# A change to a kernel

A Trainium2 kernel in Tile for eight cores. Each change is traced through the code before it is run; then its result is given, and at the end why.

## The inputs

From the reference program:

~~~python
D_MODEL = 1024
BATCH = 1
SEQ = 512
DEPTH = 1
CHUNK = 64
D_BRANCH = D_MODEL // 2
D_CONV = D_BRANCH
CONV_WIDTH = 3
D_RWKV = D_BRANCH
RWKV_HEAD_DIM = 64
RWKV_HEADS = D_RWKV // RWKV_HEAD_DIM
DECAY_LORA = 64
AICL_LORA = 64
GATE_LORA = 128
MEM_LEN = 256
MEM_HEADS = 4
D_MEM = D_BRANCH
MEM_HEAD_DIM = D_MEM // MEM_HEADS
N_BRANCH = 3
D_IN_PROJ = 3 * D_CONV + 3 * D_RWKV + D_MEM
N_GROUPS = 8
EXPERTS_PER_GROUP = 8
N_EXPERTS = N_GROUPS * EXPERTS_PER_GROUP
TOP_K = 2
D_EXPERT = 512
ROUTE_BLOCK = 128
NORM_EPS = 1e-6
GN_EPS = 64e-5
kernel_name = "hybrid_conv_rwkv7_memxattn_hmoe_block"
~~~

The reference program's inputs, by name, type and shape, before any split over the cores:

~~~text
x: bfloat16 [1, 512, 1024]
mem: bfloat16 [1, 256, 1024]
g_mix: bfloat16 [1, 1024]
g_mem: bfloat16 [1, 1024]
w_in: bfloat16 [1, 1024, 3584]
conv_w: bfloat16 [1, 512, 3]
mu_rkv: bfloat16 [1, 3, 512]
mu_wag: bfloat16 [1, 3, 1024]
w_lora1: bfloat16 [1, 1024, 64]
w_lora2: bfloat16 [1, 64, 512]
w0: bfloat16 [1, 512]
a_lora1: bfloat16 [1, 1024, 64]
a_lora2: bfloat16 [1, 64, 512]
a0: bfloat16 [1, 512]
g_lora1: bfloat16 [1, 1024, 128]
g_lora2: bfloat16 [1, 128, 512]
k_k: bfloat16 [1, 512]
k_a: bfloat16 [1, 512]
r_k: bfloat16 [1, 8, 64]
ln_x_w: bfloat16 [1, 512]
ln_x_b: bfloat16 [1, 512]
w_kv_mem: bfloat16 [1, 1024, 1024]
w_branch: bfloat16 [1, 3, 512, 1024]
w_gate: bfloat16 [1, 1024, 3072]
b_gate: bfloat16 [1, 3072]
w_o: bfloat16 [1, 1024, 1024]
g_ffn: bfloat16 [1, 1024]
w_router_group: bfloat16 [1, 1024, 8]
b_router_group: bfloat16 [1, 8]
w_router_expert: bfloat16 [1, 1024, 64]
b_router_expert: bfloat16 [1, 64]
w_exp_gate: bfloat16 [1, 64, 1024, 512]
w_exp_up: bfloat16 [1, 64, 1024, 512]
w_exp_down: bfloat16 [1, 64, 512, 1024]
g_final: bfloat16 [1024]
~~~

## The kernel

This version passes the check below. Parts that the changes do not touch are left out, as marked.

~~~python
import numpy as np
import ml_dtypes
import concourse.bass as bass
import concourse.tile as tile
from concourse import mybir
F32 = mybir.dt.float32
BF = mybir.dt.bfloat16
F16 = mybir.dt.float16
U32 = mybir.dt.uint32
I32 = mybir.dt.int32
ALU = mybir.AluOpType
ACTF = mybir.ActivationFunctionType
AX = mybir.AxisListType
GRP = [list(range(8))]
ALL8 = ("core_a", "core_b", "hbm")
CAP = 48
NS = 8 * CAP
NF = 11
NFF = 4
EOFF = [0, 8, 16, 24, 32, 40, 124, 136, 144, 159, 167.25, 56, 64, 90, 98, 106, 114, 48, 82] + [0, 8, 16, 24, 32]
KDEC = float(np.exp(-0.5))
def input_shard_spec():
    return {
        "w_lora1": (None, None, ALL8),
        "a_lora1": (None, None, ALL8),
        "g_lora1": (None, None, ALL8),
        "w_lora2": (None, None, ALL8),
        "a_lora2": (None, None, ALL8),
        "g_lora2": (None, None, ALL8),
        "w0": (None, ALL8),
        "a0": (None, ALL8),
        "k_k": (None, ALL8),
        "k_a": (None, ALL8),
        "ln_x_w": (None, ALL8),
        "ln_x_b": (None, ALL8),
        "mu_rkv": (None, None, ALL8),
        "r_k": (None, ALL8, None),
        "conv_w": (None, ALL8, None),
        "w_branch": (None, None, None, ALL8),
        "w_exp_gate": (None, ALL8, None, None),
        "w_exp_up": (None, ALL8, None, None),
        "w_exp_down": (None, ALL8, None, None),
    }
def _const_f32():
    s = np.arange(128)[:, None] % 64
    t = np.arange(64)[None, :]
    ident = np.eye(128)
    mu_s = s < t
    mu_i = s <= t
    ml = s > t
    iota = np.broadcast_to(np.arange(128)[None, :], (128, 128))
    cent = np.concatenate([np.eye(64) - 1.0 / 64, np.zeros((64, 64))])
    return np.concatenate([ident, mu_s, mu_i, ml, iota, cent], axis=1).astype(np.float32)
def _const_bf():
    p = np.arange(128)
    u = (p[:, None] < p[None, :]).astype(np.float32)
    ones = np.ones((128, 128), np.float32)
    return np.concatenate([np.eye(128), u, ones], axis=1).astype(ml_dtypes.bfloat16)
class InOrder:
    def __init__(self, tc, eng, dma=False):
        self.tc, self.eng, self.dma = tc, eng, dma
    def __getattr__(self, name):
        f = getattr(self.eng, name)
        def call(*a, **k):
            r = f(*a, **k)
            if self.dma or "dma_start" not in name:
                self.tc.keep_in_program_order(r)
            return r
        return call
def kernel(tc, ins, outs, dbg=None):
    nc = tc.nc
    V, A, T, P = InOrder(tc, nc.vector), InOrder(tc, nc.scalar), InOrder(tc, nc.tensor), InOrder(tc, nc.gpsimd)
    SP = InOrder(tc, nc.sync, True)
    out = outs[0]
    pid = nc.sync.partition_id()
    hv = {}
    def tap(name, ap):
        if dbg is not None and name in dbg:
            SP.dma_start(out=dbg[name], in_=ap)
    cf_d = nc.inline_tensor(_const_f32(), name="cst_f32")
    cb_d = nc.inline_tensor(_const_bf(), name="cst_bf")
    row = np.zeros((8, 12), np.float32)
    for c in range(8):
        row[c, 0:8] = c * 8 + np.arange(8) + 1
        row[c, 8] = c
    row_d = nc.inline_tensor(row, name="cst_row")
    fa_d = nc.dram_tensor("fa_rows", [1024, 1024], BF)
    from contextlib import ExitStack
    es = ExitStack()
    with es:
        cp = es.enter_context(tc.tile_pool(name="const", bufs=1))
        pp = es.enter_context(tc.psum_pool(name="psum", bufs=8))
        gp = es.enter_context(tc.tile_pool(name="glob", bufs=1))
        bp = es.enter_context(tc.tile_pool(name="big", bufs=1))
        def ps(shape, dt=F32, name="ps"):
            return pp.tile(shape, dt, tag="ps", name=name, bufs=5)
        def pf(shape, dt=F32, name="pf"):
            return pp.tile(shape, dt, tag="pf", name=name, bufs=2)
        def pg1(shape, dt=F32, name="pg"):
            return pp.tile(shape, dt, tag="pg", name=name, bufs=1)
        def at(kb, shape, dt, name):
            return bp.tile(shape, dt, name=name, offset=int(kb * 1024))
        mixes = ExitStack()
        mp = mixes.enter_context(tc.tile_pool(name="mix", bufs=1))
        def mt(shape, dt, name, **kw):
            return mp.tile(shape, dt, name=name, **kw)
        def f5(slot, shape, dt, name):
            return at(136 + 2.0625 * slot, shape, dt, name)
        def ff(shape, dt, name):
            return mp.tile(shape, dt, name=name, tag="ff", bufs=NFF)
        def warm(n, rhs, k):
            pw_ = pg1([128, 512])
            for _ in range(n):
                T.matmul(pw_[:, 0:rhs.shape[1]], identb[0:k, :], rhs, start=True, stop=True)
        wu = at(0, [128, 512], BF, "wu")
        V.memset(wu[:], 0.0)
        pwu = pf([128, 512])
        for _ in range(9):
            T.matmul(pwu[:], wu[:, 0:128], wu[:], start=True, stop=True)
        cb = cp.tile([128, 384], BF, name="cb")
        A.dma_start(out=cb[:], in_=cb_d[:])
        identb = cb[:, 0:128]
        ustrict = cb[:, 128:256]
        onesb = cb[:, 256:384]
        x_sb = at(106, [128, 4, 1024], BF, "x_sb")
        xv = ins["x"][0].rearrange("(tt p) d -> p tt d", p=128)
        SP.dma_start(out=x_sb[:, 0, :], in_=xv[:, 0, :])
        SP.dma_start(out=x_sb[:, 1, :], in_=xv[:, 1, :])
        SP.dma_start(out=x_sb[:, 2, :], in_=xv[:, 2, :])
        SP.dma_start(out=x_sb[:, 3, :], in_=xv[:, 3, :])
        gm = mt([128, 8], BF, "gm")
        A.dma_start(out=gm[:], in_=ins["g_mix"][0].rearrange("(p k) -> p k", k=8))
        muw = mt([128, 3, 8], BF, "muw")
        A.dma_start(out=muw[:], in_=ins["mu_wag"][0].rearrange("i (p k) -> p i k", k=8))
        l1 = mt([128, 8, 32], BF, "l1")
        P.dma_start(out=l1[:, :, 0:8], in_=ins["w_lora1"][0].rearrange("(p k) c -> p k c", k=8))
        P.dma_start(out=l1[:, :, 8:16], in_=ins["a_lora1"][0].rearrange("(p k) c -> p k c", k=8))
        P.dma_start(out=l1[:, :, 16:32], in_=ins["g_lora1"][0].rearrange("(p k) c -> p k c", k=8))
        cf = cp.tile([128, 512], F32, name="cf")
        ident = cf[:, 0:128]
        maskMQ = cf[:, 128:256]
        maskL = cf[:, 256:320]
        iota = cf[:, 320:448]
        cent = cf[0:64, 448:512]
        w_in = at(122, [128, 8, 256], BF, "w_in")
        w_inb = at(126, [128, 8, 256], BF, "w_inb")
        wv = ins["w_in"][0].rearrange("(p k) c -> p k c", k=8)
        def load_win(i):
            blk = [3, 4, 5, 0, 1, 2][i]
            w = w_inb if i >= 4 else w_in
            SP.dma_start(out=w[:, :, 64 * (i % 4):64 * (i % 4) + 64], in_=wv[:, :, bass.ds(pid * 64 + 512 * blk, 64)])
        hq = (pid // 2) * 128
        rmask = f5(6, [64, 512], F32, "rmask")
        small = mt([128, 16], BF, "small")
        V.memset(small[:], 0.0)
        vec = lambda ap: ap.rearrange("(p o) -> p o", o=1)
        load_win(0)
        load_win(1)
        mus = mt([64, 3], BF, "mus")
        SP.dma_start(out=mus[:], in_=ins["mu_rkv"][0].rearrange("i c -> c i"))
        SP.dma_start(out=small[64:128, 0:1], in_=vec(ins["k_k"][0]))
        load_win(2)
        load_win(3)
        SP.dma_start(out=small[0:64, 0:1], in_=vec(ins["w0"][0]))
        SP.dma_start(out=small[0:64, 1:2], in_=vec(ins["a0"][0]))
        SP.dma_start(out=small[0:64, 8:9], in_=vec(ins["k_a"][0]))
        l2 = mt([64, 2, 64], BF, "l2")
        SP.dma_start(out=l2[:, 0, :], in_=ins["w_lora2"][0])
        SP.dma_start(out=l2[:, 1, :], in_=ins["a_lora2"][0])
        mem_sb = at(90, [128, 2, 1024], BF, "mem_sb")
        w_kv = at(84, [128, 8, 256], BF, "w_kv")
        SP.dma_start(out=mem_sb[:], in_=ins["mem"][0].rearrange("(t p) d -> p t d", p=128))
        gmm = mt([128, 8], BF, "gmm")
        SP.dma_start(out=gmm[:], in_=ins["g_mem"][0].rearrange("(p k) -> p k", k=8))
        kvv = ins["w_kv_mem"][0].rearrange("(p k) c -> p k c", k=8)
        SP.dma_start(out=w_kv[:, :, 0:128], in_=kvv[:, :, bass.ds(hq, 128)])
        SP.dma_start(out=w_kv[:, :, 128:256], in_=kvv[:, :, bass.ds(hq + 512, 128)])
        P.memset(rmask[:], 1.0)
        P.memset(rmask[:].rearrange("p (c t) -> p c t", t=64)[:, :, 0:1], 0.0)
        gl2 = mt([128, 64], BF, "gl2")
        P.dma_start(out=gl2[:], in_=ins["g_lora2"][0])
        P.dma_start(out=small[0:64, 4:5], in_=vec(ins["r_k"][0, 0]))
        P.dma_start(out=small[0:64, 5:8], in_=ins["conv_w"][0])
        w_rt = gp.tile([128, 8, 72], BF, name="w_rt")
        b_rt = gp.tile([64, 72], BF, name="b_rt")
        gff = gp.tile([128, 8], BF, name="gff")
        gfin = gp.tile([128, 1024], BF, name="gfin")
        crow = gp.tile([128, 12], F32, name="crow")
        exw = {}
        pend = [(e, m) for e in range(8) for m in range(3)]
        def gate(w, g):
            w0_ = w[0:1]
            while len(w0_.shape) > 2:
                w0_ = w0_[:, 0]
            P.tensor_copy(w0_[:, 0:1], g)
        def load_experts(n, g=None):
            for i in range(n):
                if not pend:
                    return
                e, m = pend.pop(0)
                w = at(EOFF[3 * e + m], [128, 4, 1024] if m == 2 else [128, 8, 512], BF, f"wx{e}{m}")
                if g is not None:
                    gate(w, g)
                if m < 2:
                    SP.dma_start(out=w[:], in_=ins["w_exp_up" if m else "w_exp_gate"][0, e].rearrange("(p k) f -> p k f", k=8))
                else:
                    SP.dma_start(out=w[:], in_=ins["w_exp_down"][0, e].rearrange("(k p) f -> p k f", p=128))
                exw[e, m] = w
        mhalf = cp.tile([128, 8], F32, name="mhalf")
        V.memset(mhalf[:], -0.5)
        def rsq(o, i):
            n, f = o.shape
            P.tensor_tensor(o, i, mhalf[0:n, 0:f], op=ALU.pow)
        xT = at(114, [128, 8, 512], BF, "xT")
        ssq = mt([128, 4], F32, "ssq")
        rst = mt([128, 4], F32, "rst")
        rsth = mt([128, 2, 4], BF, "rsth")
        l1s = at(130, [128, 8, 128], BF, "l1s")
        pmg = mt([128, 2, 3, 8], F32, "pmg")
        gmf = mt([128, 8], F32, "gmf")
        V.tensor_copy(gmf[:], gm[:])
        gmb3 = gmf[:].unsqueeze(1).to_broadcast([128, 3, 8])
        V.tensor_tensor(pmg[:, 1, :, :], muw[:], gmb3, op=ALU.mult)
        V.tensor_tensor(pmg[:, 0, :, :], gmb3, pmg[:, 1, :, :], op=ALU.subtract)
        l1t = f5(2, [128, 8, 64], F32, "l1t")
        for i, (c0, c1) in enumerate([(0, 8), (8, 16), (16, 32)]):
            w = c1 - c0
            for q in range(2):
                P.tensor_tensor(l1t[:, :, 32 * q + c0:32 * q + c1], l1[:, :, c0:c1],
                                pmg[:, q, i, :].unsqueeze(2).to_broadcast([128, 8, w]), op=ALU.mult)
        for tt in range(4):
# ... lines 232 to 244 left out
        def gx_h(kt):
            A.mul(gxh[:, kt, :], xT[:, kt, :], gmf[:, kt:kt + 1])
        def gx_l(eng, kt):
            if eng is P:
                gxt = f5(7 + kt % 2, [128, 512], F32, "gxt")
                P.tensor_tensor(gxt[:], xT[:, kt, :], gmf[:, kt:kt + 1].to_broadcast([128, 512]), op=ALU.mult)
                P.tensor_tensor(gxl[:, kt, :], gxt[:], gxh[:, kt, :], op=ALU.subtract)
                return
            eng.scalar_tensor_tensor(gxl[:, kt, :], xT[:, kt, :], gmf[:, kt:kt + 1], gxh[:, kt, :], op0=ALU.mult, op1=ALU.subtract)
# ... lines 254 to 259 left out
        def bcast_rows(o, hl, n):
            for tt in range(o.shape[1] // 128):
                for h in range(2):
                    T.matmul(o[:, tt * 128:(tt + 1) * 128], hl[:, h, tt:tt + 1].to_broadcast([128, n]), identb, start=(h == 0), stop=(h == 1))
        pl = ps([128, 512])
        for kt in range(8):
            T.matmul(pl[:], l1s[:, kt, :], xT[:, kt, :], start=(kt == 0), stop=(kt == 7))
            if kt == 1:
                bcast_rows(pbc[:], rsth, 128)
        rbc = mt([128, 512], F32, "rbc")
        A.copy(rbc[:], pbc[:])
        gx_l(V, 1)
        ls = f5(0, [128, 513], F32, "ls")
        V.memset(ls[:, 0:1], 0.0)
        V.tensor_tensor(ls[:, 1:513], pl[:], rbc[:], op=ALU.mult)
        lp = f5(1, [32, 512], F32, "lp")
        lq = f5(2, [32, 512], F32, "lq")
# ... lines 277 to 286 left out
        P.tensor_copy(gmmf[:], gmm[:])
        def wk_split(k0):
            k_ = slice(k0, k0 + 2)
            t_ = slice(k0 % 4, k0 % 4 + 2)
            P.tensor_tensor(wkt[:, t_, :], w_kv[:, k_, :], gmmf[:, k_].unsqueeze(2).to_broadcast([128, 2, 256]), op=ALU.mult)
            P.tensor_copy(wkh[:, k_, :], wkt[:, t_, :])
            P.tensor_tensor(w_kv[:, k_, :], wkt[:, t_, :], wkh[:, k_, :], op=ALU.subtract)
# ... lines 294 to 302 left out
        for kt in (2, 3, 6, 7):
            gx_l(V, kt)
        def mm8(o, wfn, lo, ks=range(8), cols=slice(0, 512)):
            src = gxl if lo else gxh
            for kt in ks:
                T.matmul(o, wfn(kt), src[:, kt, cols], start=(kt == 0 and not lo), stop=(lo and kt == 7))
        mx = at(98, [128, 8, 256], BF, "mx")
        mss = mt([128, 2], F32, "mss")
        mssh = mt([128, 2, 4], BF, "mssh")
        def f_msq(tt):
            junk = ff([128, 1024], BF, "junkm")
            A.activation(junk[:], mem_sb[:, tt, :], ACTF.Square, accum_out=mss[:, tt:tt + 1])
        def f_mt(kg):
            pt = pf([128, 2, 256], BF)
            for ki in range(2):
                kt = 2 * kg + ki
                for tt in range(2):
                    T.transpose(pt[:, ki, tt * 128:(tt + 1) * 128], mem_sb[:, tt, :].rearrange("t (p k) -> t p k", k=8)[:, :, kt], identb)
            A.copy(mx[:, 2 * kg:2 * kg + 2, :], pt[:])
        g1t = mt([1, 1], F32, "g1t")
        P.tensor_copy(g1t[:], lw[0:1, 0:1])
        g1 = g1t[:]
        gate(w_inb, g1)
        load_win(4)
        load_win(5)
        SP.dma_start(out=w_inb[:, :, 128:256], in_=wv[:, :, bass.ds(hq + 3072, 128)])
        SP.dma_start(out=cf[:], in_=cf_d[:])
        w_br = at(78, [128, 3, 4, 128], BF, "w_br")
        w_gt = at(72, [128, 8, 3, 128], BF, "w_gt")
        lnwb = mt([128, 2, 64], BF, "lnwb")
        SP.dma_start(out=lnwb[:, 0, :], in_=ins["ln_x_w"][0].partition_broadcast(128))
        SP.dma_start(out=lnwb[:, 1, :], in_=ins["ln_x_b"][0].partition_broadcast(128))
        gtv = ins["w_gate"][0].rearrange("(p k) (n c) -> p k n c", k=8, n=3)
        gate(w_gt, g1)
        for n in range(3):
            SP.dma_start(out=w_gt[:, :, n, :], in_=gtv[:, :, n, bass.ds(pid * 128, 128)])
        bgt = mt([128, 3], BF, "bgt")
        bgv = ins["b_gate"][0].rearrange("(n c) -> c n", n=3)
        SP.dma_start(out=bgt[:], in_=bgv[bass.ds(pid * 128, 128), :])
        gate(w_br, g1)
        for n in range(3):
            SP.dma_start(out=w_br[:, n, :, :], in_=ins["w_branch"][0, n].rearrange("(k p) c -> p k c" if n == 2 else "(p k) c -> p k c", p=128))
        load_experts(6, g1)
        SP.dma_start(out=crow[:], in_=row_d[:][bass.ds(pid, 1), :].rearrange("o c -> (o c)").partition_broadcast(128))
        SP.dma_start(out=w_rt[:, :, 0:8], in_=ins["w_router_group"][0].rearrange("(p k) c -> p k c", k=8))
        SP.dma_start(out=w_rt[:, :, 8:72], in_=ins["w_router_expert"][0].rearrange("(p k) c -> p k c", k=8))
        SP.dma_start(out=b_rt[:, 0:8], in_=ins["b_router_group"][0].partition_broadcast(64))
        SP.dma_start(out=b_rt[:, 8:72], in_=ins["b_router_expert"][0].partition_broadcast(64))
        SP.dma_start(out=gff[:], in_=ins["g_ffn"][0].rearrange("(p k) -> p k", k=8))
        SP.dma_start(out=gfin[:], in_=ins["g_final"][:].partition_broadcast(128))
        w_os = [None, None]
        wov = ins["w_o"][0].rearrange("(k p) c -> p k c", p=128)
        def load_wo(i, kb, g=None):
            t_ = w_os[i] = at(kb, [128, 4, 1024], BF, f"w_o{i}")
            if g is not None:
                gate(t_, g)
            SP.dma_start(out=t_[:], in_=wov[:, 4 * i:4 * i + 4, :])
        load_wo(1, 48, g1)
        wk_split(0)
        wk_split(2)
        f_msq(0)
        f_msq(1)
        def f_mss():
            V.tensor_scalar(mss[:], mss[:], 1.0 / 1024, 1e-6, op0=ALU.mult, op1=ALU.add)
            rsq(mss[:], mss[:])
            P.tensor_copy(mssh[:, 0, 0:2], mss[:])
            P.tensor_tensor(mssh[:, 1, 0:2], mss[:], mssh[:, 0, 0:2], op=ALU.subtract)
        mbc = mt([128, 256], F32, "mbc")
        kT = at(174.25, [128, 256], F32, "kT")
        vm = at(134, [128, 2, 128], F32, "vm")
        pkv = [None] * 3
        def f_mbc():
            pmb = pf([128, 256])
            bcast_rows(pmb[:], mssh, 128)
            A.copy(mbc[:], pmb[:])
        def f_k(h):
            if h == 0:
                pkv[0] = pf([128, 256])
            w = (wkh, w_kv)[h]
            for kt in range(8):
                T.matmul(pkv[0][:], w[:, kt, 0:128], mx[:, kt, :], start=(h == 0 and kt == 0), stop=(h == 1 and kt == 7))
        def f_v(tt):
            if tt == 0:
                pkv[1] = pf([128, 2, 128])
            pvm = pkv[1][:, tt, :]
            for kt in range(8):
                for h, w in enumerate((wkh, w_kv)):
                    T.matmul(pvm, mx[:, kt, tt * 128:(tt + 1) * 128], w[:, kt, 128:256], start=(h == 0 and kt == 0), stop=(h == 1 and kt == 7))
        def f_kv():
            V.tensor_tensor(kT[:], pkv[0][:], mbc[:], op=ALU.mult)
            for tt in range(2):
                V.tensor_scalar(vm[:, tt, :], pkv[1][:, tt, :], mss[:, tt:tt + 1], None, op0=ALU.mult)
        sm = mt([128, 16], F32, "sm")
        V.tensor_copy(small[64:128, 2:3], mus[:, 1:2])
        V.tensor_copy(small[0:64, 2:3], mus[:, 0:1])
        V.tensor_copy(small[0:64, 3:4], mus[:, 2:3])
        V.tensor_copy(sm[:, 0:9], small[:, 0:9])
        V.tensor_scalar(sm[:, 9:11], sm[:, 2:4], -1.0, 1.0, op0=ALU.mult, op1=ALU.add)
        V.tensor_scalar(sm[:, 11:13], sm[:, 0:2], 0.5, None, op0=ALU.mult)
        V.tensor_scalar(sm[:, 13:14], sm[:, 8:9], 0.5, None, op0=ALU.mult)
        V.tensor_scalar(sm[:, 14:15], sm[:, 8:9], -0.5, 1.0, op0=ALU.mult, op1=ALU.add)
        l2f = mt([64, 2, 64], F32, "l2f")
        V.tensor_copy(l2f[:], l2[:])
        ones1 = mt([128, 1], F32, "ones1")
        V.memset(ones1[:], 1.0)
        RK = f5(0, [128, 513], F32, "RK")
        VB = at(159, [128, 513], F32, "VB")
        V.memset(RK[:, 0:1], 0.0)
        V.memset(VB[:, 0:1], 0.0)
        p1 = ps([128, 512])
        p2 = ps([128, 512])
        w1 = lambda kt: w_in[:, kt, 0:128]
        w2 = lambda kt: w_in[:, kt, 128:256]
        mm8(p1[:], w1, False)
        mm8(p2[:], w2, False)
        wth = f5(10, [64, 512], F32, "wth")
        A.activation(wth[:], lw[:], ACTF.Tanh)
        mm8(p1[:], w1, True, (0, 1, 4, 5, 2, 3, 6, 7))
        for kg in range(4):
            f_mt(kg)
        pw = ps([64, 512])
        T.matmul(pw[:], l2f[:, 0, :], wth[:], start=True, stop=True)
        pa = ps([64, 512])
        T.matmul(pa[:], l2f[:, 1, :], la[:], start=True, stop=True)
        mm8(p2[:], w2, True)
        V.tensor_tensor(RK[:, 1:513], p1[:], rbc[:], op=ALU.mult)
        rk0 = f5(7, [128, 512], F32, "rk0")
        A.mul(rk0[:], RK[:, 1:513], sm[:, 9:10])
        V.scalar_tensor_tensor(rk0[:], RK[:, 0:512], sm[:, 2:3], rk0[:], op0=ALU.mult, op1=ALU.add)
        rr = rk0[0:64, :]
        kk0 = rk0[64:128, :]
        kkr = f5(2, [128, 512], F32, "kkr")
        A.mul(kkr[64:128, :], kk0, sm[64:128, 0:1])
        logw = f5(1, [64, 512], F32, "logw")
        A.activation(logw[:], pw[:], ACTF.Tanh, bias=sm[0:64, 11:12], scale=0.5)
        V.tensor_scalar(logw[:], logw[:], -0.5 * KDEC, -0.5 * KDEC, op0=ALU.mult, op1=ALU.add)
        LL = ff([64, 512], F32, "LL")
        V.tensor_tensor_scan(LL[:], rmask[:], logw[:], 0.0, op0=ALU.mult, op1=ALU.add)
        ksq = f5(8, [128, 512], F32, "ksq")
        A.activation(ksq[64:128, :], kkr[64:128, :], ACTF.Square)
        ath = f5(10, [64, 512], F32, "ath")
        A.activation(ath[:], pa[:], ACTF.Tanh, bias=sm[0:64, 12:13], scale=0.5)
        pk = ps([128, 4])
        for tt in range(4):
            T.matmul(pk[:, tt:tt + 1], ksq[64:128, tt * 128:(tt + 1) * 128], ones1[64:128, :], start=True, stop=True)
        V.tensor_tensor(VB[:, 1:513], p2[:], rbc[:], op=ALU.mult)
        vv = f5(9, [64, 512], F32, "vv")
        A.mul(vv[:], VB[0:64, 1:513], sm[0:64, 10:11])
        kss = mt([128, 4], F32, "kss")
        kssh = mt([128, 2, 4], BF, "kssh")
        V.tensor_scalar(kss[:], pk[:], 1e-24, None, op0=ALU.max)
        rsq(kss[:], kss[:])
        wk_split(4)
        wk_split(6)
        f_mss()
        p3 = pg1([128, 512])
        w3 = lambda kt: w_inb[:, kt, 0:128]
        mm8(p3[:], w3, False)
        p4 = pf([128, 256])
        w4 = lambda kt: w_inb[:, kt, 128:256]
        v8 = lambda ap: ap.rearrange("p (c t) -> p c t", t=64)
        eL = mt([64, 8, 65], F32, "eL")
        V.memset(eL[:, :, 0:1], 1.0)
        A.activation(eL[:, :, 1:65], v8(LL[:]), ACTF.Exp)
        eN = f5(3, [64, 512], F32, "eN")
        A.activation(eN[:], LL[:], ACTF.Exp, scale=-1.0)
        kfac = f5(4, [64, 512], F32, "kfac")
        V.tensor_scalar(kfac[:], ath[:], sm[0:64, 13:14], sm[0:64, 14:15], op0=ALU.mult, op1=ALU.add)
        kt_ = f5(1, [64, 512], F32, "kt_")
        V.tensor_tensor(kt_[:], kk0, kfac[:], op=ALU.mult)
        V.tensor_copy(kssh[:, 0, :], kss[:])
        V.tensor_tensor(kssh[:, 1, :], kss[:], kssh[:, 0, :], op=ALU.subtract)
        pkb = ps([64, 512])
        bcast_rows(pkb[:], kssh, 64)
        mm8(p3[:], w3, True)
        def f_p4(i):
            mm8(p4[:], w4, i >= 2, range(4 * (i % 2), 4 * (i % 2) + 4), bass.ds(hv["T"], 256))
        kkn = f5(8, [64, 512], F32, "kkn")
        V.tensor_tensor(kkn[:], kkr[64:128, :], pkb[:], op=ALU.mult)
        bb = f5(0, [64, 512], F32, "bb")
        V.scalar_tensor_tensor(bb[:], ath[:], 1.0, kkn[:], op0=ALU.add, op1=ALU.mult)
        AR = at(167.25, [64, 4, 2, 128], F32, "AR")
        be = at(161.25, [64, 512], F32, "be")
        ka = at(163.25, [64, 512], F32, "ka")
        h4 = lambda ap: ap.rearrange("p (t h c) -> p t h c", h=2, c=64)
        e4 = eL[:].rearrange("p (t h) c -> p t h c", h=2)
        a4 = AR[:].rearrange("p t a (h c) -> p t a h c", h=2)
        V.tensor_tensor(ka[:], kt_[:], eN[:], op=ALU.mult)
        V.tensor_tensor(a4[:, :, 1], h4(rr), e4[:, :, :, 1:65], op=ALU.mult)
        V.scalar_tensor_tensor(vv[:], VB[0:64, 0:512], sm[0:64, 3:4], vv[:], op0=ALU.mult, op1=ALU.add)
        def ar_half(j0):
            js = slice(j0, j0 + 2)
            ts = slice(j0 * 128, j0 * 128 + 256)
            V.scalar_tensor_tensor(a4[:, js, 0], h4(kkn[:])[:, js], -1.0, e4[:, js, :, 0:64], op0=ALU.mult, op1=ALU.mult)
            V.scalar_tensor_tensor(be[:, ts], bb[:, ts], 0.5, eN[:, ts], op0=ALU.mult, op1=ALU.mult)
        ar_half(0)
        hv["T"] = (nc.tensor.partition_id() % 2) * 256
        ar_half(2)
        hv["V"] = (nc.vector.partition_id() % 2) * 256
        def split(name, src):
            yh = ff([src.shape[0], 2, src.shape[1]], BF, f"yh_{name}")
            A.copy(yh[:, 0, :], src)
            V.tensor_tensor(yh[:, 1, :], src, yh[:, 0, :], op=ALU.subtract)
            return yh
        def send_branch(name, yh, off, nk=4):
            ya = at(off, [128, nk, 2, 2048 // nk], BF, f"ya_{name}")
            st_ = ExitStack()
            cc = st_.enter_context(tc.collective(replica_groups=GRP, shared_outs=[ya[:]], sems=1))
            (s,) = cc.sems
            cc.remote_dma_broadcast_einops(ya[:].rearrange("p k h f -> p k (h f)"), yh[:].rearrange("p h f -> p (h f)"),
                                           remote_sem=s, repeat="R p f -> S (R p) f" if nk == 4 else "R p f -> S p R f", strict_dest=False)
            def finish():
                cc.wait_inc(s, 16, acquire=[ya[:]])
                st_.close()
            return ya, finish
        MNQ = at(106, [128, 4, 2, 2, 64], F32, "MNQ")
        TM = at(171.25, [128, 4, 3, 64], F32, "TM")
        PP = at(110, [128, 4, 128], F32, "PP0")
        Y = at(114, [128, 4, 64], F32, "Y0")
        X0 = at(116, [128, 4, 128], F32, "X0")
        R0 = [slice(0, 64), slice(64, 128)]
        q2s = []
        def tm_half(jj):
            q = ps([128, 2, 3, 64])
            for i, src in enumerate([vv, be, ka]):
                for ji in range(2):
                    j = 2 * jj + ji
                    if i:
                        T.transpose(q[:, ji, i, :], src[:, j * 128:(j + 1) * 128], ident[0:64, 0:64])
                    else:
                        T.matmul(q[:, ji, i, :], src[:, j * 128:(j + 1) * 128], cent, start=True, stop=True)
            A.copy(TM[:, 2 * jj:2 * jj + 2, :, :], q[:])
        def nv(j):
            for h in range(2):
                T.matmul(q2s[j][R0[h], 64:128], MNQ[R0[h], j, 1, 0, :], TM[R0[h], j, 0, :], start=True, stop=True)
            A.copy(X0[:, j, :], q2s[j][:, 0:128])
        def prep(j):
            q = ps([128, 2, 2, 64])
            for m, src in ((1, ka), (0, be)):
                for h in range(2):
                    c = 2 * j + h
                    T.matmul(q[R0[h], m, :, :], src[:, 64 * c:64 * c + 64], AR[:, j, :, 64 * h:64 * h + 64], start=True, stop=True)
            V.tensor_tensor(MNQ[:, j, :, :, :], q[:], maskMQ.rearrange("p (a t) -> p a t", a=2).unsqueeze(1).to_broadcast([128, 2, 2, 64]), op=ALU.mult)
            q = ps([128, 192])
            q2s.append(q)
            for h in range(2):
                c = 2 * j + h
                T.matmul(q[R0[h], 128:192], AR[:, j, 0, 64 * h:64 * h + 64], be[:, 64 * c:64 * c + 64], start=True, stop=True)
            T.transpose(q[:, 0:64], AR[:, j, 0, :], ident[0:64, 0:64])
            V.tensor_tensor(PP[:, j, 0:64], q[:, 128:192], maskL, op=ALU.mult)
            for r0 in R0:
                P.tensor_tensor(Y[r0, j, :], MNQ[r0, j, 0, 0, :], ident[r0, r0], op=ALU.add)
            if j:
                nv(j - 1)
        tm_half(0)
        rk = f5(10, [64, 512], F32, "rk")
        P.tensor_tensor(rk[:], rr, kt_[:], op=ALU.mult)
        f_p4(0)
        prep(0)
        cgu = ff([128, 512], F32, "cgu")
        V.tensor_tensor(cgu[:], p3[:], rbc[:], op=ALU.mult)
        f_p4(1)
        prep(1)
        cu = ff([64, 514], F32, "cu")
        V.memset(cu[:, 0:2], 0.0)
        V.tensor_tensor(cu[:, 2:514], cgu[0:64, :], cgu[64:128, :], op=ALU.mult)
        tm_half(1)
        cv = ff([64, 512], F32, "cv")
        A.mul(cv[:], cu[:, 2:514], sm[0:64, 7:8])
        f_p4(2)
        prep(2)
        V.scalar_tensor_tensor(cv[:], cu[:, 1:513], sm[0:64, 6:7], cv[:], op0=ALU.mult, op1=ALU.add)
        f_p4(3)
        prep(3)
        nv(3)
        sg = f5(6, [128, 512], F32, "sg")
        A.activation(sg[:], lg[:], ACTF.Tanh, scale=0.5)
        from collections import deque
        fills = deque()
        def fill(n=1):
            for _ in range(n):
                if fills:
                    fills.popleft()()
        yac_ = [None]
        def f_conv():
            V.scalar_tensor_tensor(cv[:], cu[:, 0:512], sm[0:64, 5:6], cv[:], op0=ALU.mult, op1=ALU.add)
        def f_conv2():
            V.tensor_tensor(cv[:], cv[:], VB[64:128, 1:513], op=ALU.mult)
            tap("yc", cv[:])
            yhc = split("c", cv[:])
            yac_[0] = send_branch("c", yhc, 90)
        qT = at(165.25, [128, 256], F32, "qT")
        def f_q():
            V.tensor_tensor(qT[:], p4[:], rbc[:, bass.ds(hv["V"], 256)], op=ALU.mult)
        g_t = mt([128, 4, 64], F32, "g_t")
        add_g = mt([128, 4, 64], F32, "add_g")
        lnf = mt([128, 2, 64], F32, "lnf")
        gl2f = mt([128, 64], F32, "gl2f")
        bon = mt([128, 4], F32, "bon")
        ys = mt([128, 4, 64], F32, "ys")
        P.tensor_copy(gl2f[:], gl2[:])
        P.tensor_copy(lnf[:], lnwb[:])
        def f_bonus():
            pb = ps([128, 4])
            for tt in range(4):
                T.matmul(pb[:, tt:tt + 1], rk[:, tt * 128:(tt + 1) * 128], sm[0:64, 4:5], start=True, stop=True)
            V.tensor_copy(bon[:], pb[:])
            pvr = ps([128, 4, 64])
            for j in range(4):
                T.transpose(pvr[:, j, :], vv[:, j * 128:(j + 1) * 128], ident[0:64, 0:64])
            A.copy(ys[:], pvr[:])
            A.activation(sg[:], sg[:], ACTF.Copy, bias=0.5, scale=0.5)
        def f_gt():
            pg = ps([128, 4, 64])
            for tt in range(4):
                T.matmul(pg[:, tt, :], sg[:, tt * 128:(tt + 1) * 128], gl2f[:], start=True, stop=True)
            A.copy(g_t[:], pg[:])
            P.tensor_tensor(add_g[:], ys[:], bon[:].unsqueeze(2).to_broadcast([128, 4, 64]), op=ALU.mult)
            P.tensor_tensor(add_g[:], add_g[:], lnf[:, 1, :].unsqueeze(1).to_broadcast([128, 4, 64]), op=ALU.add)
            P.tensor_tensor(add_g[:], add_g[:], g_t[:], op=ALU.mult)
            P.tensor_tensor(g_t[:], g_t[:], lnf[:, 0, :].unsqueeze(1).to_broadcast([128, 4, 64]), op=ALU.mult)
        SC = 128 ** -0.5
        pT = at(132, [128, 2, 256], F32, "pT")
        mx8 = mt([128, 12], F32, "mx8")
        scs = [None, None]
        pes = [None, None]
        def f_sc(hh):
            sc = scs[hh] = pf([128, 2, 256])
            m2_ = slice(2 * hh, 2 * hh + 2)
            for i in range(2):
                tt = 2 * hh + i
                T.matmul(sc[:, i, :], qT[:, tt * 128:(tt + 1) * 128], kT[:], start=True, stop=True)
            V.tensor_reduce(mx8[:, m2_], sc[:], axis=AX.X, op=ALU.max)
            V.tensor_scalar(mx8[:, m2_], mx8[:, m2_], -SC, None, op0=ALU.mult)
            pe = pes[hh] = ff([128, 2, 256], F32, "pe")
            for i in range(2):
                tt = 2 * hh + i
                A.activation(pe[:, i, :], sc[:, i, :], ACTF.Exp, bias=mx8[:, tt:tt + 1], scale=SC, accum_out=mx8[:, 4 + tt:5 + tt])
        def f_pT(hh):
            pe = pes[hh]
            V.reciprocal(mx8[:, 8 + 2 * hh:10 + 2 * hh], mx8[:, 4 + 2 * hh:6 + 2 * hh])
            for i in range(2):
                tt = 2 * hh + i
                P.tensor_tensor(pe[:, i, :], pe[:, i, :], mx8[:, 8 + tt:9 + tt].to_broadcast([128, 256]), op=ALU.mult)
            def rest():
                ptp = pf([128, 2, 256])
                for i in range(2):
                    for m in range(2):
                        T.transpose(ptp[:, m, i * 128:(i + 1) * 128], pe[:, i, m * 128:(m + 1) * 128], ident)
                A.copy(pT[:, :, hh * 256:(hh + 1) * 256], ptp[:])
            return rest
        rests = [None, None]
        def f_pTa(hh):
            rests[hh] = f_pT(hh)
        def f_pTb(hh):
            rests[hh]()
        yam_ = [None]
        def f_out():
            po = pf([128, 256])
            for m in range(2):
                T.matmul(po[:], vm[:, m, :], pT[:, m, :], start=(m == 0), stop=(m == 1))
            if dbg is not None:
                tap_m = f5(8, [64, 512], F32, "tap_m")
                A.copy(tap_m[:], po[:])
                tap("ym", tap_m[:])
            yhm = split("m", po[:])
            yac_[0][1]()
            yam_[0] = send_branch("m", yhm, 98, 8)
# ... lines 671 to 673 left out
        def f_gate(n, part):
            if part == 0:
                pgt_[0] = (pf if n == 2 else pg1)([128, 512])
            pgt = pgt_[0]
            mm8(pgt[:], lambda kt: w_gt[:, kt, n, :], part >= 2, range(4 * (part % 2), 4 * (part % 2) + 4))
            if part == 3:
                A.copy(gth[:, n, :], pgt[:])
                P.tensor_tensor(gth[:, n, :], gth[:, n, :], rbc[:], op=ALU.mult)
        def f_gtanh(n):
            A.activation(gth[:, n, :], gth[:, n, :], ACTF.Tanh, bias=hb_g[:, n:n + 1], scale=0.5)
        z = mt([128, 512], F32, "z")
        def proj(n, ya, first):
            ppj = pf([128, 512])
            for k in range(8 if n == 2 else 0):
                for h in range(2):
# ... lines 689 to 701 left out
        L = lambda f, *a: fills.append(lambda: f(*a))
# ... lines 703 to 706 left out
        PT = MNQ[:, :, 0, 0, :]
        load_experts(2)
        for lev in range(6):
            PN = at([112, 110][lev % 2], [128, 4, 128], F32, f"PP{lev + 1}")
            YN = at([114, 115][lev % 2], [128, 4, 64], F32, f"Y{lev + 1}") if lev else Y
# ... lines 712 to 732 left out
            PP = PN
            PT = PP[:, :, 64:128]
            Y = YN
        XP = at(112, [128, 4, 128], F32, "XF")
# ... lines 737 to 748 left out
        xh = at(81, [64, 1024], BF, "xh")
        SP.dma_start(out=xh[:], in_=ins["x"][0][bass.ds(pid * 64, 64), :])
        load_experts(2)
        GHS = at(118, [64, 3, 8, 64], F32, "GHS")
# ... lines 753 to 761 left out
        RT = f5(9, [64, 4, 2, 64], F32, "RT")
        pq_ = [None, None]
        def f_rt(h):
            pq = ps([64, 4, 64])
            for j in range(4):
                T.matmul(pq[:, j, :], XP[R0[h], j, 0:64], MNQ[R0[h], j, 0, 1, :], start=True, stop=True)
            V.tensor_tensor(RT[:, :, h, :], pq[:], AR[:, :, 1, 64 * h:64 * h + 64], op=ALU.add)
        def f_py():
            py = ps([128, 4, 64])
            for h in range(2):
                r0 = R0[h]
                for j in range(4):
                    T.matmul(py[r0, j, :], MNQ[r0, j, 0, 1, :], XP[r0, j, 64:128], start=True, stop=False)
                    T.matmul(py[r0, j, :], MNQ[r0, j, 1, 1, :], TM[r0, j, 0, :], start=False, stop=True)
            A.copy(ys[:], py[:])
# ... lines 777 to 780 left out
        S = [None, GHS[:, 1, 0, :]]
# ... lines 782 to 826 left out
        ppr = proj(1, yar, None)
        warm(16, yar[:, 0, 0, :], 128)
        zr_ = z[:].rearrange("p (s t) -> p s t", t=64)
        ztr = f5(8, [128, 512], F32, "ztr")
# ... lines 831 to 845 left out
        gffe = gp.tile([128, 8], F32, name="gffe")
# ... lines 847 to 878 left out
        XA = at(72, [128, 4, 1024], BF, "XA")
        inf = gp.tile([128, 4, 8], F32, name="inf")
# ... lines 881 to 883 left out
        xcc.remote_dma_broadcast_einops(XA[:], hs[:], remote_sem=xs0, repeat="R p f -> S (R p) f", strict_dest=False)
        warm(12, w_os[0][:, 0, 0:512], 128)
        info = mt([64, 8], F32, "info")
        rt8 = mt([64, 8], F32, "rt8")
        ri8 = mt([64, 8], U32, "ri8")
        V.memset(info[:, 6:8], 0.0)
        V.max(rt8[:], lg_[:, 0:8])
# ... lines 891 to 902 left out
        re8 = mt([64, 8], F32, "re8")
        rei = mt([64, 8], U32, "rei")
        V.max(re8[:], sel[:])
        V.tensor_tensor(gw[:, 2:3], re8[:, 1:2], re8[:, 0:1], op=ALU.subtract)
# ... lines 907 to 923 left out
        wp = es.enter_context(tc.tile_pool(name="work", bufs=1, reuse_waits="tile"))
        gcol = inf[:, :, 0:1].rearrange("p k o -> p (k o)")
        own = wp.tile([128, 4], F32, name="own")
        V.tensor_tensor(own[:], gcol, crow[:, 8:9].to_broadcast([128, 4]), op=ALU.is_equal)
        ownb = wp.tile([128, 4], BF, name="ownb")
# ... lines 929 to 933 left out
        infb = wp.tile([128, 4, 16], BF, name="infb")
        V.tensor_copy(infb[:, :, 0:8], inf[:])
        V.tensor_tensor(infb[:, :, 8:16], inf[:], infb[:, :, 0:8], op=ALU.subtract)
        grk = wp.tile([128, 4], F32, name="grk")
        V.scalar_tensor_tensor(grk[:], prk[:], 1.0, own[:], op0=ALU.add, op1=ALU.mult)
        V.tensor_scalar(grk[:], grk[:], -1.0, None, op0=ALU.add)
        Gm = wp.tile([128, 4, 128], BF, name="Gm")
        V.tensor_tensor(Gm[:], iota.unsqueeze(1).to_broadcast([128, 4, 128]), grk[:].unsqueeze(2).to_broadcast([128, 4, 128]), op=ALU.is_equal)
        warm(5, cb[:], 128)
        pgi = ps([128, 16])
        for k in range(4):
            T.matmul(pgi[:], Gm[:, k, :], infb[:, k, :], start=(k == 0), stop=(k == 3))
        xg = wp.tile([128, 1024], BF, name="xg")
        def xg_half(h):
            q = ps([128, 128, 4])
            h4_ = slice(4 * h, 4 * h + 4)
            for k in range(4):
                T.matmul(q[:], Gm[:, k, :], XA[:, k, :].rearrange("t (p k) -> t p k", k=8)[:, :, h4_], start=(k == 0), stop=(k == 3))
            xv_ = xg[:].rearrange("t (p k) -> t p k", k=8)[:, :, h4_]
            if h:
                A.copy(xv_[:, 0:64], q[:, 0:64])
                V.tensor_copy(xv_[:, 64:128], q[:, 64:128])
            else:
                A.copy(xv_, q[:])
        xg_half(0)
        gi = wp.tile([128, 8], F32, name="gi")
        V.tensor_copy(gi[:], pgi[:, 0:8])
        V.tensor_tensor(gi[:], gi[:], pgi[:, 8:16], op=ALU.add)
        m1 = wp.tile([128, 8], F32, name="m1")
        m2 = wp.tile([128, 8], F32, name="m2")
        mkf = wp.tile([128, 8], F32, name="mkf")
        mk = wp.tile([128, 8], BF, name="mk")
# ... lines 966 to 971 left out
        erk = wp.tile([128, 8], F32, name="erk")
        V.scalar_tensor_tensor(erk[:], pre[:], 1.0, mkf[:], op0=ALU.add, op1=ALU.mult)
        V.tensor_scalar(erk[:], erk[:], -1.0, None, op0=ALU.add)
        Sm = wp.tile([128, 8, CAP], BF, name="Sm")
        V.tensor_tensor(Sm[:], iota[:, 0:CAP].unsqueeze(1).to_broadcast([128, 8, CAP]),
                        erk[:].unsqueeze(2).to_broadcast([128, 8, CAP]), op=ALU.is_equal)
        xg_half(1)
        warm(2, cb[:], 128)
        Sf = Sm[:].rearrange("p e c -> p (e c)")
        xe = wp.tile([128, 8, NS], BF, name="xe")
        def xe_part(c0, c1):
            for kg in range(4):
                q = (pf if c0 and kg < 2 else ps)([128, 2, c1 - c0])
                for i in range(2):
                    kt = 2 * kg + i
                    T.matmul(q[:, i, :], xg[:].rearrange("t (p k) -> t p k", k=8)[:, :, kt], Sf[:, c0:c1], start=True, stop=True)
                A.mul(xe[:, 2 * kg, c0:c1], q[:, 0, :], gffe[:, 2 * kg:2 * kg + 1])
                V.tensor_scalar(xe[:, 2 * kg + 1, c0:c1], q[:, 1, :], gffe[:, 2 * kg + 1:2 * kg + 2], None, op0=ALU.mult)
        xe_part(0, 2 * CAP)
        xe_part(2 * CAP, 5 * CAP)
        yT = wp.tile([128, 8, NS], BF, name="yT")
        hids = {}
        def gate_up(e):
# ... lines 995 to 1001 left out
            th = wp.tile([128, 4, CAP], F32, name="th", bufs=2)
            A.activation(th[:], pgu[:, 0, :, :], ACTF.Tanh, scale=0.5)
            V.scalar_tensor_tensor(th[:], th[:], 1.0, pgu[:, 0, :, :], op0=ALU.add, op1=ALU.mult)
            hid = wp.tile([128, 4, CAP], BF, name="hid", bufs=2)
            V.tensor_tensor(hid[:], th[:], pgu[:, 1, :, :], op=ALU.mult)
            hids[e] = hid
        def down(e):
            wd, hid = exw[e, 2], hids[e]
            pd = ps([128, 8, CAP])
            for m in range(8):
                for ft in range(4):
                    T.matmul(pd[:, m, :], wd[:, ft, m * 128:(m + 1) * 128], hid[:, ft, :], start=(ft == 0), stop=(ft == 3))
            A.copy(yT[:, :, e * CAP:(e + 1) * CAP], pd[:])
# ... lines 1015 to 1017 left out
        wx = wp.tile([128, 8], F32, name="wx")
        V.tensor_scalar(m1[:], m1[:], gi[:, 3:4], None, op0=ALU.mult)
        V.scalar_tensor_tensor(wx[:], m2[:], gi[:, 4:5], m1[:], op0=ALU.mult, op1=ALU.add)
        Sw = wp.tile([128, 8, CAP], BF, name="Sw")
        P.tensor_tensor(Sw[:], Sm[:], wx[:].unsqueeze(2).to_broadcast([128, 8, CAP]), op=ALU.mult)
        Dg = wp.tile([128, 128], BF, name="Dg")
        V.tensor_scalar(Dg[:], ident, gi[:, 5:6], None, op0=ALU.mult)
        mg = wp.tile([128, 4, 8], F32, name="mg")
        mgb = wp.tile([128, 4, 8], BF, name="mgb")
# ... lines 1027 to 1029 left out
        idx = wp.tile([128, 4], U32, name="idx")
        C = wp.tile([128, 3, 128], BF, name="C")
        def combine_prep():
# ... lines 1033 to 1041 left out
            for h in range(2):
                q = pf([128, 512])
                T.matmul(q[:], Dg[:], xg[:, h * 512:(h + 1) * 512], start=True, stop=False)
                pcs.append(q)
            V.tensor_tensor(mg[:], pra[:], mg[:], op=ALU.mult)
            idf = wp.tile([128, 4], F32, name="idf")
# ... lines 1048 to 1051 left out
        def combine_t(s3):
            if s3 == 0:
                Ysl[0] = at(40, [128, 3, 1024], BF, 'Ysl')
            q = ps([128, 1024], BF)
            for m in range(8):
                T.transpose(q[:, m * 128:(m + 1) * 128], yT[:, m, s3 * 128:(s3 + 1) * 128], identb)
            A.copy(Ysl[0][:, s3, 0:512], q[:, 0:512])
            V.tensor_copy(Ysl[0][:, s3, 512:1024], q[:, 512:1024])
        def combine_m(s3):
            for h in range(2):
                T.matmul(pcs[h][:], C[:, s3, :], Ysl[0][:, s3, h * 512:(h + 1) * 512], start=False, stop=(s3 == 2))
        flag = wp.tile([128, 1], U32, name="flag")
        mE = wp.tile([128, 2, 4, 64], BF, name="mE")
        def mark_experts():
            for i in range(2):
                V.tensor_tensor(mE[:, i, :, :], iota[:, 1:65].unsqueeze(1).to_broadcast([128, 4, 64]),
                                inf[:, :, 1 + i:2 + i].to_broadcast([128, 4, 64]), op=ALU.is_equal)
        def count_slots():
            pc = pg1([128, 72])
            for k in range(4):
                for i in range(2):
                    T.matmul(pc[:, 0:64], onesb, mE[:, i, k, :], start=(k == 0 and i == 0), stop=False, skip_group_check=True)
            for k in range(4):
                T.matmul(pc[:, 64:72], onesb, mgb[:, k, :], start=False, stop=(k == 3), skip_group_check=True)
            fl = wp.tile([128, 73], F32, name="fl")
            V.tensor_scalar(fl[:, 0:64], pc[:, 0:64], CAP + 0.5, None, op0=ALU.is_gt)
            V.tensor_scalar(fl[:, 64:72], pc[:, 64:72], 128.5, None, op0=ALU.is_gt)
            V.tensor_reduce(fl[:, 72:73], fl[:, 0:72], axis=AX.X, op=ALU.max)
            V.tensor_copy(flag[:], fl[:, 72:73])
# ... lines 1081 to 1102 left out
        vf = wp.tile([128, 512], BF, name="vf")
        fs = wp.tile([128, 4], F32, name="fs")
# ... lines 1105 to 1178 left out
        with branch.Else():
            for k in range(4):
                ot = at(136 + 2 * k, [128, 1024], BF, f"ot{k}")
                P.indirect_dma_start(out=ot[:], out_offset=None, in_=fa_d[:],
                                     in_offset=bass.IndirectOffsetOnAxis(ap=idx[:, k:k + 1], axis=0),
                                     bounds_check=1023, oob_is_err=False)
                (SP if k % 2 == 0 else A).dma_start(out=ov[:, k, :], in_=ot[:])
~~~

## The check

Each version is built for the chip and then run in the instruction-level simulator with its race detector on. The run must end, and the outputs must be finite and agree with the reference within bounds. A version can fail by a data race, a semaphore race, a deadlock, NaN or inf, wrong values, a read of memory that it has not written, or a refusal by the build. The simulator fills memory that was never written with NaN and refuses most reads of bytes that still belong to an earlier tile. Tile gives a tile its slot at its first write; tiles of one tag take their slots in the order in which the code first writes them, while other ready work may be reordered; a deadlock over slots is found when the kernel is built.

## Change 1, to the kernel above

~~~diff
--- before.py
+++ after.py
@@ -73,7 +73,7 @@
     SP = InOrder(tc, nc.sync, True)
     out = outs[0]
     pid = nc.sync.partition_id()
-    hv = {}
+    half_d = nc.inline_tensor(np.array([[256 * (c % 2)] for c in range(8)], np.uint32), name="cst_half")
     def tap(name, ap):
         if dbg is not None and name in dbg:
             SP.dma_start(out=dbg[name], in_=ap)
@@ -108,8 +108,8 @@
             return at(136 + 2.0625 * slot, shape, dt, name)
         def ff(shape, dt, name):
             return mp.tile(shape, dt, name=name, tag="ff", bufs=NFF)
-        def warm(n, rhs, k):
-            pw_ = pg1([128, 512])
+        def warm(n, rhs, k, alloc=None):
+            pw_ = (alloc or pg1)([128, 512])
             for _ in range(n):
                 T.matmul(pw_[:, 0:rhs.shape[1]], identb[0:k, :], rhs, start=True, stop=True)
         wu = at(0, [128, 512], BF, "wu")
@@ -175,6 +175,8 @@
         kvv = ins["w_kv_mem"][0].rearrange("(p k) c -> p k c", k=8)
         SP.dma_start(out=w_kv[:, :, 0:128], in_=kvv[:, :, bass.ds(hq, 128)])
         SP.dma_start(out=w_kv[:, :, 128:256], in_=kvv[:, :, bass.ds(hq + 512, 128)])
+        half_t = mt([1, 1], U32, "half_t")
+        SP.dma_start(out=half_t[:], in_=half_d[:][bass.ds(pid, 1), :])
         P.memset(rmask[:], 1.0)
         P.memset(rmask[:].rearrange("p (c t) -> p c t", t=64)[:, :, 0:1], 0.0)
         gl2 = mt([128, 64], BF, "gl2")
@@ -359,7 +361,6 @@
             SP.dma_start(out=t_[:], in_=wov[:, 4 * i:4 * i + 4, :])
         load_wo(1, 48, g1)
         wk_split(0)
-        wk_split(2)
         f_msq(0)
         f_msq(1)
         def f_mss():
@@ -418,8 +419,6 @@
         wth = f5(10, [64, 512], F32, "wth")
         A.activation(wth[:], lw[:], ACTF.Tanh)
         mm8(p1[:], w1, True, (0, 1, 4, 5, 2, 3, 6, 7))
-        for kg in range(4):
-            f_mt(kg)
         pw = ps([64, 512])
         T.matmul(pw[:], l2f[:, 0, :], wth[:], start=True, stop=True)
         pa = ps([64, 512])
@@ -452,13 +451,12 @@
         kssh = mt([128, 2, 4], BF, "kssh")
         V.tensor_scalar(kss[:], pk[:], 1e-24, None, op0=ALU.max)
         rsq(kss[:], kss[:])
-        wk_split(4)
-        wk_split(6)
+        for k0 in (2, 4, 6):
+            wk_split(k0)
         f_mss()
         p3 = pg1([128, 512])
         w3 = lambda kt: w_inb[:, kt, 0:128]
         mm8(p3[:], w3, False)
-        p4 = pf([128, 256])
         w4 = lambda kt: w_inb[:, kt, 128:256]
         v8 = lambda ap: ap.rearrange("p (c t) -> p c t", t=64)
         eL = mt([64, 8, 65], F32, "eL")
@@ -472,11 +470,17 @@
         V.tensor_tensor(kt_[:], kk0, kfac[:], op=ALU.mult)
         V.tensor_copy(kssh[:, 0, :], kss[:])
         V.tensor_tensor(kssh[:, 1, :], kss[:], kssh[:, 0, :], op=ALU.subtract)
+        half = nc.values_load(half_t[0:1, 0:1], engines=[mybir.EngineType.PE, mybir.EngineType.DVE], min_val=0, max_val=256)
         pkb = ps([64, 512])
         bcast_rows(pkb[:], kssh, 64)
         mm8(p3[:], w3, True)
+        for kg in range(4):
+            f_mt(kg)
+        p4 = pf([128, 256])
         def f_p4(i):
-            mm8(p4[:], w4, i >= 2, range(4 * (i % 2), 4 * (i % 2) + 4), bass.ds(hv["T"], 256))
+            mm8(p4[:], w4, i >= 2, range(4 * (i % 2), 4 * (i % 2) + 4), bass.ds(half, 256))
+        for i in range(2):
+            f_p4(i)
         kkn = f5(8, [64, 512], F32, "kkn")
         V.tensor_tensor(kkn[:], kkr[64:128, :], pkb[:], op=ALU.mult)
         bb = f5(0, [64, 512], F32, "bb")
@@ -496,9 +500,7 @@
             V.scalar_tensor_tensor(a4[:, js, 0], h4(kkn[:])[:, js], -1.0, e4[:, js, :, 0:64], op0=ALU.mult, op1=ALU.mult)
             V.scalar_tensor_tensor(be[:, ts], bb[:, ts], 0.5, eN[:, ts], op0=ALU.mult, op1=ALU.mult)
         ar_half(0)
-        hv["T"] = (nc.tensor.partition_id() % 2) * 256
         ar_half(2)
-        hv["V"] = (nc.vector.partition_id() % 2) * 256
         def split(name, src):
             yh = ff([src.shape[0], 2, src.shape[1]], BF, f"yh_{name}")
             A.copy(yh[:, 0, :], src)
@@ -557,11 +559,9 @@
         tm_half(0)
         rk = f5(10, [64, 512], F32, "rk")
         P.tensor_tensor(rk[:], rr, kt_[:], op=ALU.mult)
-        f_p4(0)
         prep(0)
         cgu = ff([128, 512], F32, "cgu")
         V.tensor_tensor(cgu[:], p3[:], rbc[:], op=ALU.mult)
-        f_p4(1)
         prep(1)
         cu = ff([64, 514], F32, "cu")
         V.memset(cu[:, 0:2], 0.0)
@@ -593,7 +593,7 @@
             yac_[0] = send_branch("c", yhc, 90)
         qT = at(165.25, [128, 256], F32, "qT")
         def f_q():
-            V.tensor_tensor(qT[:], p4[:], rbc[:, bass.ds(hv["V"], 256)], op=ALU.mult)
+            V.tensor_tensor(qT[:], p4[:], rbc[:, bass.ds(half, 256)], op=ALU.mult)
         g_t = mt([128, 4, 64], F32, "g_t")
         add_g = mt([128, 4, 64], F32, "add_g")
         lnf = mt([128, 2, 64], F32, "lnf")
~~~

### Trace

1. The diff, hunk by hunk.
 - `hv` goes; `half_d`, an inline uint32 DRAM tensor of shape [8, 1] holding 0, 256, 0, 256 and so on, replaces it.
 - `warm` gets `alloc=None`; the tile is `(alloc or pg1)([128, 512])`. Tag `pg`, 1 slot.
 - `half_t`, [1, 1] U32 in the mix pool, is filled by an SP DMA from row `pid`.
 - `wk_split(2)` moves from beside `wk_split(0)` to just before `wk_split(4)`. Touches `wkt`, `wkh`, `w_kv`.
 - The four `f_mt(kg)` move from between the two lo passes of `p1` and `p2` to after the lo pass of `p3`. Touches tag `pf` (2 slots), `mem_sb`, `mx`.
 - `half = nc.values_load(...)` on PE and DVE is new, before `pkb`.
 - `p4 = pf(...)` moves after the `f_mt` calls; `f_p4(0)` and `f_p4(1)` move from around `prep(0)` and `prep(1)` to directly after it.
 - Both `partition_id()` values for T and V go; `f_p4` and `f_q` slice by `half`.

2. `warm`. With the default, `alloc or pg1` is `pg1`. The printed calls, such as `warm(5, cb[:], 128)`, pass three arguments. Same tile, same tag; this closes.

3. `half_d` and `half_t`. Who writes the four bytes before the first read? `SP.dma_start(out=half_t[:], in_=half_d[:][bass.ds(pid, 1), :])` does, with `pid = nc.sync.partition_id()`, so the offset register is SP's own. For core 0 the value is 0, for core 3 it is 256, for core 7 it is 256. This equals the old `(partition_id() % 2) * 256`. The shapes are [1, 1] on both sides, with no cast. The kernel's `crow` load picks a row of an inline tensor by the same expression form. The memory growth is one tiny tile, and the mix pool's full total cannot be formed because some allocations are left out.

4. `values_load`. It reads `half_t[0:1, 0:1]`, a named tile, on PE and DVE. Could a register be loaded before the DMA lands? The DMA's write and the load's read are both accesses to one tile, and Tile derives the RAW wait from its access history. The wait must be for the full completion count: the Trainium skill's DMA page states that only the full 16 means all data landed, and a [1, 1] transfer runs on one engine with the other 15 counts posted at once. Tile's generated wait is on completion, not an intermediate value. The SP DMAs before it load inputs into fresh bytes (`x_sb`, `w_in`, `mem_sb`, `w_kv`), so nothing ahead of it on SP waits for PE or DVE at this point.

5. Use of `half`. `src[:, kt, cols]` with `bass.ds(half, 256)`: `gxh` and `gxl` have 512 columns, since `gx_l` writes `gxl[:, kt, :]` from `xT[:, kt, :]`. Extremes are 0..255 and 256..511, in bounds, and `max_val=256` gives 256 + 256 = 512. The matmul is on PE and `f_q` is on DVE, exactly the engines listed. The byte offset is 512 in BF and 1024 in F32, both element-aligned. No printed line still reads `hv`; the left-out lines are said to be untouched by the change.

6. `wk_split` by hand. k0=0: `t_` is 0:2. k0=2: `t_` is 2:4. k0=4: `t_` is 0:2 again. k0=6: `t_` is 2:4. All run on P in the order 0, 2, 4, 6, as before. Is `wkt` still live where split 2 now stands? The allocation of `wkt` is left out, so another tile might lie over it. But splits 4 and 6 already stood at this position, and split 6 writes and reads the same half `wkt[:, 2:4, :]`. In `wkt`, split 2 therefore touches only bytes that are in use there in either version. The overwrite between split 2 and split 6 is a WAR on P between accesses Tile tracks. The Trainium skill's GPSIMD page warns that Pool instructions are not a barrier between cores, but each core here reads its own partitions.

7. Do the readers of split 2's results still come later? `wkh[:, 2:4]` and `w_kv[:, 2:4]` are read by `f_k` and `f_v`, which need `mx`; their printed definitions only run from calls in left-out lines, which use the `fills` queue created after `prep(3)`. No printed call precedes the new position.

8. The moved `f_mt`. `mem_sb` occupies 90 to 94 KB and `mx` 98 to 102 KB. Does any line between the old and new places take these bytes? The `at`/`f5` tiles printed there are f5 slots at 136 KB and above and `VB` at 159 KB, the latter earlier. `yac` at 90 and `yam` at 98 come in `f_conv2` and `f_out`, later. `load_experts(6, g1)` took 0 to 48 KB. Thus the transposes still read `mem_sb`, and `mx` is filled before its readers.

9. Slots of `pf`. First writes now run: four `pt` tiles, then `p4`. Before, they ran the same way, because the four `f_mt` calls stood earlier still and `p4` was first written in `f_p4(0)`. By hand: pt0 in slot a, pt1 in slot b, pt2 waits for the copy of pt0, pt3 for that of pt1, and `p4` waits for the copy of pt2. The copies are `A.copy(mx...)` on ScalarE. What stands before them there? The `eL` and `eN` exponentials, which need `LL`, from `logw`, from `pw`, a matmul earlier on T. `A.mul(vv...)` needs `VB`, from `p2`, also earlier on T. No copy needs anything T issues later, so there is no cycle.

10. Does holding `p4` earlier starve `pf`? Between the new and old places of `f_p4(0)` the printed lines take `ps` tiles (`tm_half`, `prep`) and no `pf` tile. `p4` is freed by `f_q`, as before; the later `pf` tiles keep their relative order and have one slot until then.

11. `ps` (5 slots) across the block: `p1`, `p2`, `pw`, `pa`, `pk`, then `pkb`. `pkb` needs `p1`'s slot, read by the `RK` multiply, which precedes on V and needs only T work issued earlier. `pg` holds `p3` until `cgu`; nothing new claims `pg`.

12. Accumulation in `p4`. `f_p4(0)`: gxh, kt 0..3, `start` at kt 0. `f_p4(1)`: gxh, kt 4..7. Kept below: `f_p4(2)` gxl 0..3 and `f_p4(3)` gxl 4..7 with `stop` at 7. Only one start occurs. Could another group's `first_mm` clear its bits, which the PSUM page says covers the whole bank? PSUM tiles are padded to a bank, so `pkb`, `tm_half` and `prep` tiles are elsewhere. `w4` reads `w_inb[:, :, 128:256]`, loaded by the third `w_inb` DMA, tracked on that tile, and that DMA stands on SP behind `load_win(4)`, which waits for the `g1` gate from `lw`.

13. Remaining order: `f_mss` on P now follows one more split; `mss` comes from `f_msq` earlier, and `kssh` needs only `rsq(kss)`, which precedes the splits. A delay, not a cycle.

14. Weighing. No certain or possible fault was followed to a failure. The riskiest new access is the PE and DVE register read of `half_t`, closed by the DMA that writes it under that tile name and by bounds 0 to 256 in a 512-column operand. What remains open is how the builder treats the two-engine load. The forecast is a pass.

Verdict before the run: it passes the check (chance of passing: 82 in 100).

### Result

The version passed the check.

## Why change 1 passed

A near version deadlocked:

~~~text
concourse.bass_interp.DeadlockException: Deadlock detected!
Tile ya_c_790 (needed by I-791, InstRemoteDMABroadcastHostgenTriggerAnt from kernel.py::510) is waiting for a slot of tag 'offset=92160 bytes=8192 bufs=1 align_bytes=32' of pool 'big' (bufs=1); live tiles on the bytes of that tag's free slots: mem_sb_155.
Tile pg_513 (needed by I-514, InstMatmult from kernel.py::65) is waiting for a slot of tag 'pg' (without tag= or offset=, a tile's tag is its name) of pool 'psum' (bufs=1); all of that tag's slots are held by pg_470.
[cut]
~~~

From that version to this one (the hunks that bear on the fault; 6 others are left out):

~~~diff
--- before.py
+++ after.py
@@ -109,6 +109,6 @@
         def ff(shape, dt, name):
             return mp.tile(shape, dt, name=name, tag="ff", bufs=NFF)
-        def warm(n, rhs, k):
-            pw_ = pg1([128, 512])
+        def warm(n, rhs, k, alloc=None):
+            pw_ = (alloc or pg1)([128, 512])
             for _ in range(n):
                 T.matmul(pw_[:, 0:rhs.shape[1]], identb[0:k, :], rhs, start=True, stop=True)
@@ -474,9 +477,9 @@
         for kg in range(4):
             f_mt(kg)
-            warm(1, cb[:], 128)
-        warm(2, cb[:], 128)
         p4 = pf([128, 256])
         def f_p4(i):
-            mm8(p4[:], w4, i >= 2, range(4 * (i % 2), 4 * (i % 2) + 4), bass.ds(hv["T"], 256))
+            mm8(p4[:], w4, i >= 2, range(4 * (i % 2), 4 * (i % 2) + 4), bass.ds(half, 256))
+        for i in range(2):
+            f_p4(i)
         kkn = f5(8, [64, 512], F32, "kkn")
         V.tensor_tensor(kkn[:], kkr[64:128, :], pkb[:], op=ALU.mult)
@@ -558,9 +560,7 @@
         rk = f5(10, [64, 512], F32, "rk")
         P.tensor_tensor(rk[:], rr, kt_[:], op=ALU.mult)
-        f_p4(0)
         prep(0)
         cgu = ff([128, 512], F32, "cgu")
         V.tensor_tensor(cgu[:], p3[:], rbc[:], op=ALU.mult)
-        f_p4(1)
         prep(1)
         cu = ff([64, 514], F32, "cu")
~~~

The place most open to breaking is tag `pg`, which has one slot. `p3 = pg1([128, 512])` holds it until its last reader, `V.tensor_tensor(cgu[:], p3[:], rbc[:], op=ALU.mult)`. That line follows the V work of `prep(0)`, which reads matmuls that T issues in `prep(0)`. So nothing on T between `p3`'s matmuls and `prep(0)` may claim `pg`. In the passing version the `for kg in range(4):` loop holds only `f_mt(kg)`, which uses `pf`; `p4` is `pf` as well.

The near version also ran `warm(1, cb[:], 128)` in that loop and `warm(2, cb[:], 128)` after it; `warm` takes `pg1`. The message has pg_513 waiting for `pg`, held by pg_470, which is `p3`: it is the last `pg` tile that the code allocates before the loop, and no line between is left out. T is kept in program order by `InOrder`, so the first such `warm` matmul waits for `cgu`, V reaches `cgu` only after `prep(0)`, and `prep(0)`'s matmuls queue behind that `warm` on T. The later `f_mt` transposes queue there too, so mem_sb_155 stays live, and ya_c_790, at the same 90 KB, cannot take its slot.

The deciding rule, one slot per `bufs=1` tag with engines in program order, comes from the code and the message. The build found the cycle, so no program existed.

On a chip. No chip run of this version is shown, and a pass in the simulator leaves that open.

The trace in hindsight. The forecast was right. Step 11 decided it: "`pg` holds `p3` until `cgu`; nothing new claims `pg`" is the condition that the near version broke. Step 8 placed `mem_sb` at 90 to 94 KB, within the slot that message names, 8192 bytes from 90 KB.

Step 10 is false in "the printed lines take `ps` tiles (`tm_half`, `prep`)": between the new and old places of `f_p4(0)` only `tm_half(0)` takes one; `prep(0)` lies between those of `f_p4(1)`. Its finding stands, as neither uses `pf`.

Step 4 is false in "nothing ahead of it on SP waits for PE or DVE": the SP DMAs into `small` stand ahead of the `half_t` DMA and write bytes that `V.memset(small[:], 0.0)` wrote on DVE, so they wait for it. That memset needs nothing from SP, so no cycle follows.

The pass settles step 14's doubt about the two-engine `values_load`, in the simulator. Step 7 rests on left-out lines for the calls of `f_k` and `f_v`, as step 6 does for `wkt`.

To carry over. When work is moved or added on an in-order engine while a tile holds a one-slot tag, check that nothing issued there before that tile's last reader can run claims the same tag, helper functions that allocate included.
